# A change to a kernel

A Trainium2 kernel in Tile for eight cores. Each change is traced through the code before it is run; then its result is given, and at the end why.

## The inputs

From the reference program:

~~~python
D_MODEL = 1024
BATCH = 1
SEQ = 2048
DEPTH = 1
CHUNK = 64
WINDOW = 128
WIN_CHUNKS = WINDOW // CHUNK
A_HEADS = 8
A_KV_HEADS = 2
A_HEAD_DIM = 64
A_GROUP = A_HEADS // A_KV_HEADS
A_WIDTH = A_HEADS * A_HEAD_DIM
A_KV_WIDTH = A_KV_HEADS * A_HEAD_DIM
B_HEADS = 4
B_KEY_DIM = 64
B_VAL_DIM = 128
B_QK_WIDTH = B_HEADS * B_KEY_DIM
B_WIDTH = B_HEADS * B_VAL_DIM
B_GATE_RANK = 16
B_GATE_NORM = 16.0
N_BRANCHES = 2
RMS_EPS = 1e-6
NEG_INF = -1e30
SPLIT_SIZES = (A_WIDTH, A_KV_WIDTH, A_KV_WIDTH, A_WIDTH,
               B_QK_WIDTH, B_QK_WIDTH, B_WIDTH, B_WIDTH,
               B_GATE_RANK, N_BRANCHES * D_MODEL)
D_IN = (A_WIDTH + 2 * A_KV_WIDTH + A_WIDTH + 2 * B_QK_WIDTH + 2 * B_WIDTH
        + B_GATE_RANK + N_BRANCHES * D_MODEL)
kernel_name = "hybrid_swa_sink_gla_adaln"
_drawn_inputs = setup_float32
def setup_float32(seed: int = 0) -> dict:
    key = jax.random.key(0)
    ks = jax.random.split(key, 14)
    f32 = jnp.float32
    x = jax.random.normal(ks[0], (BATCH, SEQ, D_MODEL), f32)
    c = jax.random.normal(ks[1], (BATCH, D_MODEL), f32)
    ada_w = jax.random.normal(ks[2], (DEPTH, D_MODEL, 3 * D_MODEL), f32) * (0.5 * D_MODEL ** -0.5)
    ada_b = jax.random.normal(ks[3], (DEPTH, 3 * D_MODEL), f32) * 0.02
    norm_g = 1.0 + 0.02 * jax.random.normal(ks[4], (DEPTH, D_MODEL), f32)
    w_in = jax.random.normal(ks[5], (DEPTH, D_MODEL, D_IN), f32) * (D_MODEL ** -0.5)
    w_alpha = jax.random.normal(ks[6], (DEPTH, B_GATE_RANK, B_QK_WIDTH), f32) * (B_GATE_RANK ** -0.5)
    b_alpha = jax.random.normal(ks[7], (DEPTH, B_QK_WIDTH), f32) * 0.1
    sinks = jax.random.normal(ks[8], (DEPTH, A_HEADS), f32) * 0.5
    head_norm_g = 1.0 + 0.02 * jax.random.normal(ks[9], (DEPTH, B_VAL_DIM), f32)
    w_branch_a = jax.random.normal(ks[10], (DEPTH, A_WIDTH, D_MODEL), f32) * (A_WIDTH ** -0.5)
    w_branch_b = jax.random.normal(ks[11], (DEPTH, B_WIDTH, D_MODEL), f32) * (B_WIDTH ** -0.5)
    w_out = jax.random.normal(ks[12], (DEPTH, D_MODEL, D_MODEL), f32) * (D_MODEL ** -0.5)
    final_norm_g = 1.0 + 0.02 * jax.random.normal(ks[13], (D_MODEL,), f32)
    return {"x": x, "c": c, "ada_w": ada_w, "ada_b": ada_b, "norm_g": norm_g,
            "w_in": w_in, "w_alpha": w_alpha, "b_alpha": b_alpha, "sinks": sinks,
            "head_norm_g": head_norm_g, "w_branch_a": w_branch_a, "w_branch_b": w_branch_b,
            "w_out": w_out, "final_norm_g": final_norm_g}
def setup_float32(seed=0):
    import zlib
    import numpy as np
    out = dict(_drawn_inputs(seed))
    spreads = {}
    factors = {'ada_b': 5.238,
     'norm_g': 8.0,
     'b_alpha': 8.0,
     'sinks': 8.0,
     'head_norm_g': 29.23,
     'final_norm_g': 7.645}
    for name, (base, spread) in spreads.items():
        noise = np.random.default_rng([zlib.crc32(name.encode()), seed]).standard_normal(out[name].shape)
        drawn = base * np.exp(spread * noise) if base else spread * noise
        out[name] = __import__('jax').numpy.asarray(drawn.astype(out[name].dtype))
    for name, factor in factors.items():
        out[name] = (out[name] * factor).astype(out[name].dtype)
    return out
def setup_inputs():
    return {k: jnp.asarray(v).astype(jnp.bfloat16) for k, v in setup_float32(0).items()}
~~~

## The kernel

This version passes the check below.

~~~python
import numpy as np
import ml_dtypes
import concourse.bass as bass
from concourse import mybir
from concourse.libnrt import (
    get_dma_mask_from_physical,
    logical_to_physical_core_id,
    PhysicalAddress,
)
BF = mybir.dt.bfloat16
F32 = mybir.dt.float32
ACT = mybir.ActivationFunctionType
OP = mybir.AluOpType
AX = mybir.AxisListType
ET = mybir.EngineType
GROUPS = [list(range(8))]
def input_shard_spec():
    return {
        "ada_w": (None, None, ("core_a", "core_b", "hbm")),
        "ada_b": (None, ("core_a", "core_b", "hbm")),
    }
def _consts():
    bf = ml_dtypes.bfloat16
    ident = np.eye(128, dtype=np.float32)
    s = np.arange(128)
    same = (s[:, None] // 64) == (s[None, :] // 64)
    tri = ((s[:, None] > s[None, :]) & same).astype(np.float32)
    ind = (s[:, None] // 64 == np.arange(2)[None, :]).astype(np.float32)
    ind = np.concatenate([ind, np.ones((128, 2), np.float32)], axis=1)
    c1 = np.concatenate([ident, tri, ind], axis=1).astype(bf)
    q = np.arange(64)
    k = np.arange(128)
    dist = np.abs(q[:, None] + 64 - k[None, :]).astype(np.float32)
    slope = np.zeros((2, 64, 2, 2, 64), np.float32)
    for sd in range(2):
        for g in range(2):
            for hh in range(2):
                slope[sd, q, g, hh, q] = -(2.0 ** (-(g * 4 + hh * 2 + sd + 1)))
    bias = np.concatenate([np.concatenate([dist, dist], axis=0), slope.reshape(128, 256)], axis=1).astype(bf)
    rk = np.zeros((8, 16), np.float32)
    for r in range(8):
        rk[r, :8] = (np.arange(8) < r)
        rk[r, 8] = 1e32 if r == 0 else 0.0
    return c1, bias, rk
def kernel(tc, ins, outs):
    nc = tc.nc
    with tc.sbuf_pool(name="sb", bufs=1) as sb, tc.psum_pool(name="ps", bufs=4) as ps, \
            tc.tile_pool(name="dr", bufs=1, space=bass.MemoryType.DRAM) as dr:
        with tc.manual_schedule(engines={ET.PE, ET.Activation, ET.DVE, ET.SP}):
            _body(tc, nc, ins, outs, sb, ps, dr)
def _body(tc, nc, ins, outs, sb, ps, dr):
    x = ins["x"][0]
    out = outs[0][0]
    w_in = ins["w_in"][0].rearrange("(k p) n -> p k n", p=128)
    c1_np, bias_np, rk_np = _consts()
    c1_d = nc.inline_tensor(c1_np, "c1_const")
    bias_d = nc.inline_tensor(bias_np, "bias_const")
    rk_d = nc.inline_tensor(rk_np, "rk_const")
    def mm(name, shape=(128, 512), dt=F32):
        return ps.tile(list(shape), dt, tag="mm", name=name)
    def ax(name, shape=(128, 512), dt=F32):
        return ps.tile(list(shape), dt, tag="ax", name=name)
    SHARE = {"wG": "R0", "rbuf00": "R0", "wA": "R1", "rbuf01": "R1", "wGb": "R2", "rbuf10": "R2",
             "wQ": "R3", "rbuf11": "R3", "tz": "wB", "fin": "hT", "tgb": "tg", "prT": "adaw",
             "rs0": "lab", "rs1": "lab2", "osq1": "ed", "osq0": "kd", "m0": "pr"}
    def T(name, shape, dt=BF):
        return sb.tile(list(shape), dt, name=name, tag=SHARE.get(name, name))
    def after(inst, *names):
        for n in names:
            tc.add_manual_dep(inst.ins, n, mybir.DependencyInfo(mybir.DependencyClass.Sync, mybir.DependencyReason.DATA),
                              reason="keep the DMA queues short")
    nc.scalar.preload_act_table_set("natural_log_exp_and_others")
    cT = T("cT", [128, 8])
    nc.sync.dma_start(out=cT[:], in_=ins["c"][0].rearrange("(p k) -> p k", p=128))
    adaw = T("adaw", [128, 8, 384])
    aw = ins["ada_w"][0].rearrange("(p k) n -> p k n", p=128)
    for q in range(2):
        nc.scalar.dma_start(out=adaw[:, q * 4:q * 4 + 4, :], in_=aw[:, q * 4:q * 4 + 4, :])
    c1 = T("c1", [128, 260])
    ident = c1[:, 0:128]
    tri = c1[:, 128:256]
    ind = c1[:, 256:260]
    pid = nc.sync.partition_id()
    xt = T("xt", [128, 2, 1024])
    xh = T("xh", [64, 1024])
    nc.sync.dma_start(out=xt[:, 0, :], in_=x[bass.ds(pid * 256, 128), :])
    nc.sync.dma_start(out=xt[:, 1, :], in_=x[bass.ds(pid * 256 + 128, 128), :])
    adab = T("adab", [128, 3])
    nc.gpsimd.dma_start(out=adab[:], in_=ins["ada_b"][0].rearrange("(j p) -> p j", p=128))
    ng8 = T("ng8", [8, 128])
    nc.gpsimd.dma_start(out=ng8[:], in_=ins["norm_g"][0].rearrange("(k p) -> k p", p=128))
    wA = T("wA", [128, 8, 528])
    nc.sync.dma_start(out=c1[:], in_=c1_d[:])
    nc.sync.dma_start(out=xh[:], in_=x[bass.ds(((pid * 4 + 31) % 32) * 64, 64), :])
    nc.sync.dma_start(out=wA[:, 0:4, 272:528], in_=w_in[:, 0:4, 1536:1792])
    ones = T("ones", [128, 128])
    nc.vector.memset(ones[:], 1.0)
    eps = T("eps", [128, 1], F32)
    nc.vector.memset(eps[:], 1e-6)
    one = T("one", [128, 1], F32)
    nc.vector.memset(one[:], 1.0)
    zaT = T("zaT", [17, 256])
    nc.vector.memset(zaT[:], 1.0)
    pw = mm("pw", [128, 128])
    for i in range(46):
        nc.tensor.matmul(pw[:], ones[:], ones[:], start=True, stop=True)
    th = T("th", [128, 8])
    nc.scalar.activation(th[:], cT[:], ACT.Exp, scale=-1.0)
    cden = T("cden", [128, 8], F32)
    nc.vector.tensor_scalar(cden[:], th[:], 1.0, None, OP.add)
    nc.vector.reciprocal(cden[:], cden[:])
    cact = T("cact", [128, 8])
    nc.vector.tensor_tensor(cact[:], cT[:], cden[:], OP.mult)
    ssx = T("ssx", [128, 2, 3], F32)
    rsx = T("rsx", [128, 4], F32)
    junk = T("junk", [128, 1024])
    junk2 = T("junk2", [128, 1024])
    dg = T("dg", [128, 3, 2, 128])
    def sumsq(t):
        src = xt[:, t, :]
        nc.scalar.activation(junk[:, 0:512], src[:, 0:512], ACT.Square, accum_out=ssx[:, 0, t:t + 1])
        nc.vector.scalar_tensor_tensor(junk2[:, 0:512], src[:, 512:1024], 1.0, src[:, 512:1024], OP.mult, OP.mult,
                                       accum_out=ssx[:, 1, t:t + 1])
    def sumadd(t):
        nc.vector.tensor_tensor(rsx[:, t:t + 1], ssx[:, 0, t:t + 1], ssx[:, 1, t:t + 1], OP.add)
    def rstd(t):
        P = 64 if t == 2 else 128
        nc.scalar.activation(rsx[0:P, t:t + 1], rsx[0:P, t:t + 1], ACT.Ln, scale=1.0 / 1024, bias=eps[0:P, :])
        nc.scalar.activation(rsx[0:P, t:t + 1], rsx[0:P, t:t + 1], ACT.Exp, scale=-0.5)
    def diag(t):
        P = 64 if t == 2 else 128
        nc.vector.tensor_scalar(dg[0:P, t, 0, 0:P], ident[0:P, 0:P], rsx[0:P, t:t + 1], None, OP.mult)
        nc.vector.scalar_tensor_tensor(dg[0:P, t, 1, 0:P], ident[0:P, 0:P], rsx[0:P, t:t + 1], dg[0:P, t, 0, 0:P],
                                       OP.mult, OP.subtract)
    px = [ax(f"px{i}", [128, 2, 256]) for i in range(4)]
    pxh = mm("pxh", [128, 8, 64])
    def xtr(t):
        for k in range(8):
            if t == 2:
                dst, lhs, P = pxh[:, k, :], xh[:, k * 128:(k + 1) * 128], 64
            else:
                dst, lhs, P = px[k // 2][:, k % 2, t * 128:t * 128 + 128], xt[:, t, k * 128:(k + 1) * 128], 128
            nc.tensor.matmul(dst, lhs, dg[0:P, t, 0, 0:P], start=True, stop=False)
            nc.tensor.matmul(dst, lhs, dg[0:P, t, 1, 0:P], start=False, stop=True)
    pm = mm("pm", [128, 3])
    for k in range(8):
        for j in range(3):
            nc.tensor.matmul(pm[:, j:j + 1], adaw[:, k, j * 128:(j + 1) * 128], cact[:, k:k + 1],
                             start=(k == 0 and j == 0), stop=(k == 7), skip_group_check=True)
    sumsq(0)
    mrow = T("mrow", [128, 3], F32)
    mod_row = nc.vector.tensor_tensor(mrow[:], pm[:], adab[:], OP.add).ins.name
    mcol = T("mcol", [128, 8, 3], F32)
    with tc.collective(replica_groups=GROUPS, shared_outs=[mcol[:]], sems=1) as cc:
        inc = cc.remote_dma_broadcast_einops(mcol[:], mrow[:], remote_sem=cc.sems[0], repeat="R p f -> S p R f")
        cc.wait_inc(cc.sems[0], inc, acquire=[mcol[:]])
        sent = cc.last_trigger.ins.name
    pc = mm("pc", [128, 8], BF)
    nc.tensor.transpose(pc[:], ng8[:], ident[0:8, 0:8])
    ngc = T("ngc", [128, 8], F32)
    for i in range(26):
        nc.tensor.matmul(pw[:], ones[:], ones[:], start=True, stop=True)
    sumadd(0)
    rstd(0)
    nc.vector.tensor_copy(ngc[:], pc[:])
    sumsq(1)
    diag(0)
    sumadd(1)
    rstd(1)
    diag(1)
    xtr(0)
    xtr(1)
    loads = []
    def load(dst, src, eng=None):
        d = nc.sync.dma_start(out=dst, in_=src)
        after(d, loads[-2].ins.name if len(loads) > 3 else sent if len(loads) > 1 else mod_row)
        loads.append(d)
    wB = T("wB", [128, 8, 512])
    wQ = T("wQ", [128, 8, 512])
    wG = T("wG", [128, 8, 512])
    wqb = T("wqb", [128, 8, 256])
    wGb = T("wGb", [128, 8, 512])
    wZ = [T(f"wZ{i}", [128, 8, 512]) for i in range(4)]
    wa = T("wa", [128, 4, 1024])
    wb = T("wb", [128, 4, 1024])
    wo = T("wo", [128, 8, 1024])
    load(wA[:, :, 256:272], w_in[:, :, 2816:2832])
    load(wA[:, 4:8, 272:528], w_in[:, 4:8, 1536:1792])
    load(wA[:, :, 0:256], w_in[:, :, 512:768])
    load(wB[:], w_in[:, :, 1792:2304])
    load(wQ[:], w_in[:, :, 0:512])
    load(wG[:], w_in[:, :, 768:1280])
    load(wqb[:], w_in[:, :, 1280:1536])
    load(wGb[:], w_in[:, :, 2304:2816])
    for i in range(2):
        load(wZ[i][:], w_in[:, :, 2832 + i * 512: 2832 + (i + 1) * 512])
    walpha = T("walpha", [17, 256])
    pidg = nc.gpsimd.partition_id()
    rk = T("rk", [128, 16], F32)
    biasT = T("biasT", [128, 384])
    sk8 = T("sk8", [128, 8])
    ghead = T("ghead", [128, 1])
    fg = T("fg", [128, 512])
    for (d, s) in ((walpha[0:16, :], ins["w_alpha"][0]), (walpha[16:17, :], ins["b_alpha"][:, :]),
                   (rk[:], rk_d[bass.ds(pidg, 1), :].to_broadcast([128, 16])),
                   (sk8[:], ins["sinks"][:, :].to_broadcast([128, 8])),
                   (ghead[:], ins["head_norm_g"][0].rearrange("(p o) -> p o", o=1)),
                   (biasT[:], bias_d[:]),
                   (fg[0:64, :], ins["final_norm_g"][0:512].rearrange("(o n) -> o n", o=1).to_broadcast([64, 512])),
                   (fg[64:128, :], ins["final_norm_g"][512:1024].rearrange("(o n) -> o n", o=1).to_broadcast([64, 512]))):
        after(nc.gpsimd.dma_start(out=d, in_=s), sent)
    mflat = mcol[:].rearrange("p r j -> p (r j)")
    acol = T("acol", [128, 8], F32)
    nc.vector.scalar_tensor_tensor(acol[:], mflat[:, 8:16], 1.0, ngc[:], OP.add, OP.mult)
    hT = T("hT", [128, 8, 320])
    KS = (0, 2, 1, 3, 4, 6, 5, 7)
    for k in KS:
        dst, src = hT[:, k, 64:320], px[k // 2][:, k % 2, :]
        if k // 2 % 2:
            nc.scalar.activation(dst, src, ACT.Identity, scale=acol[:, k:k + 1], bias=mflat[:, k:k + 1])
        else:
            nc.vector.tensor_scalar(dst, src, acol[:, k:k + 1], mflat[:, k:k + 1], OP.mult, OP.add)
    def tok(t):
        return slice(64 + t * 128, 192 + t * 128)
    kb = T("kb", [128, 2, 256])
    zab = T("zab", [128, 2, 16])
    vb = T("vb", [128, 2, 512])
    pA = [mm(f"pA{t}", [128, 272]) for t in range(2)]
    for k in KS:
        for t in range(2):
            nc.tensor.matmul(pA[t][:], hT[:, k, tok(t)], wA[:, k, 256:528], start=(k == 0), stop=(k == 7))
    for t in range(2):
        nc.scalar.copy(zab[:, t, :], pA[t][:, 0:16])
        nc.scalar.copy(kb[:, t, :], pA[t][:, 16:272])
    nc.scalar.activation(junk[0:64, :], xh[:], ACT.Square, accum_out=rsx[0:64, 2:3])
    rstd(2)
    vo = T("vo", [128, 2, 128])
    ve = T("ve", [128, 2, 128])
    pV = mm("pV", [128, 3, 128])
    for t in range(2):
        for k in KS:
            nc.tensor.matmul(pV[:, t, :], hT[:, k, tok(t)], wA[:, k, 128:256], start=(k == 0), stop=(k == 7))
    gh8 = T("gh8", [128, 8])
    nc.vector.tensor_scalar(gh8[:], mflat[:, 16:24], 0.5, None, OP.mult)
    gdr = dr.tile([1024], BF, name="gdr")
    gbc = T("gbc", [128, 1024])
    nc.gpsimd.dma_start(out=gdr[:].rearrange("(b p) -> p b", p=128), in_=gh8[:])
    nc.gpsimd.dma_start(out=gbc[:], in_=gdr[:].rearrange("(o n) -> o n", o=1).to_broadcast([128, 1024]))
    pz = ax("pz", [16, 256], BF)
    for t in range(2):
        p = mm(f"pB{t}")
        for k in KS:
            nc.tensor.matmul(p[:], hT[:, k, tok(t)], wB[:, k, :], start=(k == 0), stop=(k == 7))
        if t == 0:
            diag(2)
            xtr(2)
            for tt in range(2):
                nc.tensor.transpose(pz[:, tt * 128:(tt + 1) * 128], zab[:, tt, :], ident)
            nc.vector.tensor_copy(zaT[0:16, :], pz[:])
            htmp = T("htmp", [128, 8, 64], F32)
            nc.vector.tensor_tensor(htmp[:], pxh[:], acol[:].unsqueeze(2).to_broadcast([128, 8, 64]), OP.mult)
            nc.vector.tensor_tensor(hT[:, :, 0:64], htmp[:], mflat[:, 0:8].unsqueeze(2).to_broadcast([128, 8, 64]), OP.add)
        nc.scalar.copy(vb[:, t, :], p[:])
    pl = ax("pl", [128, 2, 256])
    for t in range(2):
        nc.tensor.matmul(pl[:, t, :], zaT[:, t * 128:(t + 1) * 128], walpha[:], start=True, stop=True)
    lab = T("lab", [128, 2, 256], F32)
    nc.scalar.activation(lab[:], pl[:], ACT.Abs)
    nc.scalar.activation(lab[:], lab[:], ACT.Exp, scale=-1.0)
    nc.scalar.activation(lab[:], lab[:], ACT.Ln, bias=one[:])
    la = T("la", [128, 2, 256])
    nc.vector.scalar_tensor_tensor(la[:], pl[:], 0.0, lab[:], OP.min, OP.subtract)
    p = mm("pK", [128, 320])
    for k in KS:
        nc.tensor.matmul(p[:], wA[:, k, 0:128], hT[:, k, :], start=(k == 0), stop=(k == 7))
    kn = T("kn", [128, 320])
    kx = T("kx", [128, 320])
    nc.scalar.copy(kn[:], p[:])
    for g in range(2):
        nc.vector.tensor_copy(kx[(1 - g) * 64:(2 - g) * 64, :], kn[g * 64:(g + 1) * 64, :])
    for k in KS:
        nc.tensor.matmul(pV[0:64, 2, :], hT[:, k, 0:64], wA[:, k, 128:256], start=(k == 0), stop=(k == 7))
    nc.vector.tensor_copy(vo[:], pV[:, 0:2, :])
    nc.vector.tensor_copy(ve[64:128, :, :], pV[0:64, 0:2, :])
    nc.vector.tensor_copy(ve[0:64, 1, :], pV[64:128, 0, :])
    nc.vector.tensor_copy(ve[0:64, 0, :], pV[0:64, 2, :])
    pairs = T("pairs", [128, 128], F32)
    nc.vector.memset(pairs[:], 0.0)
    for a in range(2):
        for b in range(2):
            nc.vector.tensor_copy(pairs[a * 64:a * 64 + 64, b * 64:b * 64 + 64], ident[a * 64:a * 64 + 64, a * 64:a * 64 + 64])
    qa = T("qa", [128, 4, 4, 64])
    def qproj(jj):
        p = mm(f"pQ{jj}", [128, 2, 256])
        for j in range(2):
            for k in KS:
                nc.tensor.matmul(p[:, j, :], wQ[:, k, (jj * 2 + j) * 128:(jj * 2 + j + 1) * 128], hT[:, k, 64:320],
                                 start=(k == 0), stop=(k == 7))
        nc.scalar.activation(qa[:, :, jj * 2:jj * 2 + 2, :].rearrange("p c j q -> p j c q"),
                             p[:].rearrange("p j (c q) -> p j c q", c=4), ACT.Copy, scale=0.125)
    qproj(0)
    pe_ = ax("pe_", [128, 2, 256])
    for t in range(2):
        nc.tensor.matmul(pe_[:, t, :], tri, la[:, t, :], start=True, stop=True)
    ed = T("ed", [128, 2, 256])
    nc.scalar.activation(ed[:], pe_[:], ACT.Exp, scale=1.0 / 16)
    kd = T("kd", [128, 2, 256])
    nc.vector.tensor_tensor(kd[:], kb[:], ed[:], OP.mult)
    pd = ax("pd", [128, 2, 6])
    for g in range(2):
        for t in range(2):
            nc.tensor.matmul(pd[:, g, t * 2:t * 2 + 2], la[:, t, g * 128:(g + 1) * 128], ind[:, 0:2], start=True, stop=True)
        for t in range(2):
            nc.tensor.matmul(pd[:, g, 4:6], la[:, t, g * 128:(g + 1) * 128], ind[:, 2:4], start=(t == 0), stop=(t == 1))
    dec = T("dec", [128, 2, 6], F32)
    nc.scalar.activation(dec[:], pd[:], ACT.Exp, scale=1.0 / 16)
    sink = T("sink", [128, 4])
    for hh in range(2):
        r = slice(hh * 64, hh * 64 + 64)
        nc.vector.tensor_copy(sink[r, :].rearrange("p (s g) -> p g s", s=2),
                              sk8[r, :].rearrange("p (g j s) -> p g j s", g=2, j=2)[:, :, hh, :])
    dist = T("dist", [128, 4, 128])
    for c in range(4):
        nc.vector.tensor_copy(dist[:, c, :], biasT[:, 0:128])
    nc.vector.tensor_scalar(dist[:, 0, 0:64], biasT[:, 0:64], rk[:, 8:9], None, OP.add)
    qproj(1)
    sga = T("sga", [128, 4, 256])
    tg = T("tg", [128, 4, 256])
    sgb = T("sgb", [128, 4, 256])
    tgb = T("tgb", [128, 4, 256])
    def gatepair(w, s_, t_, jj, nm):
        p = mm(f"{nm}{jj}", [128, 2, 256])
        for j in range(2):
            for k in range(8):
                nc.tensor.matmul(p[:, j, :], w[:, k, (jj * 2 + j) * 128:(jj * 2 + j + 1) * 128],
                                 hT[:, k, 64:320], start=(k == 0), stop=(k == 7))
        nc.scalar.activation(t_[:, jj * 2:jj * 2 + 2, :], p[:], ACT.Tanh, scale=0.5)
        nc.vector.scalar_tensor_tensor(s_[:, jj * 2:jj * 2 + 2, :], t_[:, jj * 2:jj * 2 + 2, :], 1.0, p[:], OP.add, OP.mult)
    pkv = [ax("pkv0", [128, 2, 2, 128]), ax("pkv1", [128, 2, 2, 128])]
    for t in range(2):
        for hf in range(2):
            r = slice(hf * 64, hf * 64 + 64)
            for h in range(4):
                nc.tensor.matmul(pkv[hf][(h % 2) * 64:(h % 2) * 64 + 64, t, h // 2, :],
                                 kd[r, t, h * 64:(h + 1) * 64], vb[r, t, h * 128:(h + 1) * 128],
                                 start=True, stop=True)
    kv = T("kv", [128, 4, 2, 128], F32)
    for hf in range(2):
        nc.scalar.copy(kv[:].rearrange("p (t h) g v -> p h t (g v)", h=2)[:, hf, :, :],
                       pkv[hf][:].rearrange("p t g v -> p t (g v)"))
    send = T("send", [128, 2, 130])
    U = T("U", [128, 2, 128], F32)
    for c in range(1, 4):
        for g in range(2):
            nc.vector.scalar_tensor_tensor(
                send[:, g, 0:128] if c == 3 else U[:, g, :], kv[:, 0, g, :] if c == 1 else U[:, g, :],
                dec[:, g, c:c + 1], kv[:, c, g, :], OP.mult, OP.add)
    nc.vector.tensor_copy(send[:, :, 128:130], dec[:, :, 4:6])
    gat = T("gat", [128, 8, 260])
    with tc.collective(replica_groups=GROUPS, shared_outs=[gat[:]], sems=1) as cc:
        inc = cc.remote_dma_broadcast_einops(
            gat[:], send[:].rearrange("p g v -> p (g v)"), remote_sem=cc.sems[0], repeat="R p f -> S p R f")
        cc.wait_inc(cc.sems[0], inc, acquire=[gat[:]])
        sent = cc.last_trigger.ins.name
    for (d, s_) in ((wZ[2], w_in[:, :, 3856:4368]), (wZ[3], w_in[:, :, 4368:4880]),
                    (wa, ins["w_branch_a"][0].rearrange("(j d) n -> d j n", d=128)),
                    (wb, ins["w_branch_b"][0].rearrange("(j d) n -> d j n", d=128)),
                    (wo, ins["w_out"][0].rearrange("(k p) n -> p k n", p=128))):
        load(d[:], s_)
        if d is wZ[2]:
            after(loads[-1], sent)
    gatepair(wG, sga, tg, 0, "pGa")
    sc = [ax(f"sc{u}", [128, 4, 128]) for u in range(4)]
    for g in range(2):
        for sd in range(2):
            r = slice(sd * 64, sd * 64 + 64)
            nc.tensor.matmul(sc[sd * 2 + g][:], biasT[r, 128 + g * 128:256 + g * 128], dist[r, :, :], start=True, stop=False,
                             skip_group_check=True)
    for g in range(2):
        for c in range(4):
            for sd in range(2):
                r = slice(sd * 64, sd * 64 + 64)
                ksrc = kn if sd == g else kx
                nc.tensor.matmul(sc[sd * 2 + g][:, c, :], qa[r, c, g * 2:g * 2 + 2, :], ksrc[r, c * 64:c * 64 + 128],
                                 start=False, stop=True, skip_group_check=True)
    mx = T("mx", [128, 4, 4], F32)
    nm = T("nm", [128, 4, 4], F32)
    sm = T("sm", [128, 4, 4], F32)
    se = T("se", [128, 4, 4], F32)
    rd = T("rd", [128, 4, 4], F32)
    prn = T("pr", [128, 4, 4, 128])
    def softmax_max(u):
        nc.vector.tensor_reduce(mx[:, u, :], sc[u][:], AX.X, OP.max)
        nc.vector.tensor_scalar(nm[:, u, :], mx[:, u, :], sink[:, u:u + 1], -1.0, OP.max, OP.mult)
    def softmax_exp(u):
        for c in range(4):
            nc.scalar.activation(prn[:, u, c, :], sc[u][:, c, :], ACT.Exp, bias=nm[:, u, c:c + 1], accum_out=sm[:, u, c:c + 1])
        nc.scalar.activation(se[:, u, :], nm[:, u, :], ACT.Exp, bias=sink[:, u:u + 1])
    def scale_probs(a):
        nc.vector.tensor_tensor(rd[:, a:a + 2, :], sm[:, a:a + 2, :], se[:, a:a + 2, :], OP.add)
        nc.vector.reciprocal(rd[:, a:a + 2, :], rd[:, a:a + 2, :])
        for u in (a, a + 1):
            for c in range(4):
                nc.vector.tensor_scalar(prn[:, u, c, :], prn[:, u, c, :], rd[:, u, c:c + 1], None, OP.mult)
    for u in range(4):
        softmax_max(u)
    gv = gat[:].rearrange("p r (g v) -> p r g v", g=2)
    dm = T("dm", [128, 8, 2], F32)
    om = T("om", [128, 8], F32)
    nc.vector.tensor_scalar(om[:], rk[:, 0:8], -1.0, 1.0, OP.mult, OP.add)
    for g in range(2):
        nc.vector.tensor_tensor(dm[:, :, g], gv[:, :, g, 128], rk[:, 0:8], OP.mult)
        nc.vector.tensor_tensor(dm[:, :, g], dm[:, :, g], om[:], OP.add)
    S = T("S", [128, 2, 128], F32)
    for r in range(7):
        nc.vector.tensor_scalar(gv[:, r, :, 0:128], gv[:, r, :, 0:128], rk[:, r:r + 1], None, OP.mult)
    softmax_exp(0)
    softmax_exp(1)
    gatepair(wG, sga, tg, 1, "pGa")
    scale_probs(0)
    softmax_exp(2)
    qb = T("qb", [128, 2, 256])
    p = mm("pQb", [128, 2, 256])
    for g in range(2):
        for k in range(8):
            nc.tensor.matmul(p[:, g, :], wqb[:, k, g * 128:(g + 1) * 128], hT[:, k, 64:320], start=(k == 0), stop=(k == 7))
    nc.scalar.activation(qb[:], p[:], ACT.Copy, scale=0.125)
    softmax_exp(3)
    gatepair(wGb, sgb, tgb, 0, "pGb")
    gatepair(wGb, sgb, tgb, 1, "pGb")
    scale_probs(2)
    for r in range(1, 7):
        for g in range(2):
            nc.vector.scalar_tensor_tensor(S[:, g, :], gv[:, 0, g, 0:128] if r == 1 else S[:, g, :], dm[:, r, g:g + 1],
                                           gv[:, r, g, 0:128], OP.mult, OP.add)
    tz = T("tz", [128, 16, 256])
    def zm(i):
        p = mm(f"pZ{i}", [128, 2, 256])
        for j in range(2):
            b = i * 2 + j
            for k in range(8):
                nc.tensor.matmul(p[:, j, :], wZ[b // 4][:, k, (b % 4) * 128:(b % 4 + 1) * 128], hT[:, k, 64:320],
                                 start=(k == 0), stop=(k == 7))
        nc.scalar.activation(tz[:, i * 2:i * 2 + 2, :], p[:], ACT.Tanh, scale=0.5)
    zm(0)
    zm(1)
    prT = T("prT", [128, 4, 4, 128])
    for u in range(4):
        p = ax(f"pT{u}", [128, 4, 128], BF)
        for c in range(4):
            nc.tensor.transpose(p[:, c, :], prn[:, u, c, :], ident)
        nc.vector.tensor_copy(prT[:, u, :, :], p[:])
    zm(2)
    ya = T("ya", [128, 4, 256])
    py = [ax("py0", [128, 4, 128]), ax("py1", [128, 4, 128])]
    for c in range(4):
        vw = vo if c % 2 else ve
        for g in range(2):
            for sd in range(2):
                pdst = py[c // 2][sd * 64:sd * 64 + 64, g * 2:g * 2 + 2, (c % 2) * 64:(c % 2) * 64 + 64]
                nc.tensor.matmul(pdst, vw[:, c // 2, g * 64:(g + 1) * 64], prT[:, sd * 2 + g, c, :],
                                 start=True, stop=True)
    for t in range(2):
        nc.vector.scalar_tensor_tensor(ya[:, :, t * 128:(t + 1) * 128], py[t][:], 0.5, sga[:, :, t * 128:(t + 1) * 128],
                                       OP.mult, OP.mult)
    st = T("st", [128, 4, 2, 128], F32)
    stb = T("stb", [128, 4, 2, 128])
    for c in range(4):
        for g in range(2):
            prev = S[:, g, :] if c == 0 else st[:, c - 1, g, :]
            nc.vector.scalar_tensor_tensor(st[:, c, g, :], prev, dec[:, g, c:c + 1], kv[:, c, g, :], OP.mult, OP.add)
    for c in range(2):
        nc.scalar.copy(stb[:, c * 2:c * 2 + 2, :, :], st[:, c * 2:c * 2 + 2, :, :])
    zm(3)
    zm(4)
    po = [ax("po0", [128, 2, 256]), ax("po1", [128, 2, 256])]
    for c in range(4):
        for h in range(4):
            r = slice((h % 2) * 64, (h % 2) * 64 + 64)
            nc.tensor.matmul(po[h % 2][:, h // 2, c * 64:(c + 1) * 64], stb[r, c, h // 2, :],
                             qb[r, h // 2, c * 64:(c + 1) * 64], start=True, stop=True)
    osq = [T(f"osq{i}", [128, 2, 256]) for i in range(2)]
    for i in range(2):
        nc.scalar.activation(osq[i][:], po[i][:], ACT.Square)
    zm(5)
    pss = [ax(f"pss{i}", [128, 2, 256]) for i in range(2)]
    for i in range(2):
        nc.tensor.matmul(pss[i][:], ones[:], osq[i][:], start=True, stop=True)
    for k in range(8):
        nc.vector.tensor_tensor(wo[:, k, :], wo[:, k, :], gbc[:], OP.mult)
    nc.scalar.preload_act_table_set("natural_log_exp_and_others")
    gh = T("gh", [128, 1], F32)
    nc.vector.tensor_scalar(gh[:], ghead[:], 0.5, None, OP.mult)
    yb = T("yb", [128, 4, 256])
    sgbv = sgb[:].rearrange("p (a b) n -> p a b n", b=2)
    ybv = yb[:].rearrange("p (a b) n -> p a b n", b=2)
    for i in range(2):
        rs = T(f"rs{i}", [128, 2, 256], F32)
        nc.scalar.activation(rs[:], pss[i][:], ACT.Ln, scale=1.0 / 128, bias=eps[:])
        nc.scalar.activation(rs[:], rs[:], ACT.Exp, scale=-0.5)
        nc.vector.tensor_tensor(rs[:], rs[:], sgbv[:, :, i, :], OP.mult)
        nc.vector.scalar_tensor_tensor(ybv[:, :, i, :], po[i][:], gh[:], rs[:], OP.mult, OP.mult)
    zm(6)
    zm(7)
    nc.scalar.preload_act_table_set("natural_log_exp_and_others")
    mg = T("mg", [128, 8, 256])
    m0 = T("m0", [128, 2, 2, 512])
    def branch(nm_, w, y, t, i):
        p = mm(f"{nm_}{t}{i}", [128, 4, 128])
        for j in range(4):
            b = i * 4 + j
            for k in range(4):
                nc.tensor.matmul(p[:, j, :], w[:, k, b * 128:(b + 1) * 128], y[:, k, t * 128:(t + 1) * 128],
                                 start=(k == 0), stop=(k == 3))
        return p
    def bra(t, i):
        p = branch("pa", wa, ya, t, i)
        nc.vector.scalar_tensor_tensor(m0[:, t, i, :].rearrange("p (j n) -> p j n", j=4),
                                       tz[:, i * 4:i * 4 + 4, t * 128:(t + 1) * 128], 1.0, p[:], OP.add, OP.mult)
    def brb(t, i):
        p = branch("pb", wb, yb, t, i)
        m1 = sb.tile([128, 4, 128], BF, name="m1", tag="m1", bufs=2)
        nc.vector.scalar_tensor_tensor(m1[:], tz[:, 8 + i * 4:12 + i * 4, t * 128:(t + 1) * 128], 1.0, p[:], OP.add, OP.mult)
        nc.vector.tensor_tensor(mg[:, i * 4:i * 4 + 4, t * 128:(t + 1) * 128], m0[:, t, i, :].rearrange("p (j n) -> p j n", j=4),
                                m1[:], OP.add)
    fin = T("fin", [128, 4, 512])
    rbuf = [T(f"rbuf{q // 2}{q % 2}", [128, 7, 512]) for q in range(4)]
    ssf = T("ssf", [128, 4], F32)
    rsf = T("rsf", [128, 4], F32)
    po_ = [None] * 4
    def outproj(q, mid=None):
        p = mm(f"pO{q}")
        po_[q] = p
        t, o = q // 2, (q % 2) * 64
        for hf in range(2):
            nc.tensor.matmul(p[hf * 64:hf * 64 + 64, :], ident[:, o:o + 64], xt[:, t, hf * 512:hf * 512 + 512], start=True, stop=False)
        for k in range(8):
            if k == 2 and mid is not None:
                mid()
            for hf in range(2):
                nc.tensor.matmul(p[hf * 64:hf * 64 + 64, :], mg[:, k, q * 64:q * 64 + 64], wo[:, k, hf * 512:hf * 512 + 512],
                                 start=False, stop=(k == 7))
        nc.scalar.activation(junk[:, 0:512], p[:], ACT.Square, accum_out=ssf[:, q:q + 1])
    def finish(cc, q):
        pp = ax(f"pp{q}", [128, 1])
        nc.tensor.matmul(pp[:], pairs[:], ssf[:, q:q + 1], start=True, stop=True)
        nc.scalar.activation(rsf[:, q:q + 1], pp[:], ACT.Ln, scale=1.0 / 1024, bias=eps[:])
        nc.scalar.activation(rsf[:, q:q + 1], rsf[:, q:q + 1], ACT.Exp, scale=-0.5)
        nc.vector.scalar_tensor_tensor(fin[:, q, :], po_[q][:], rsf[:, q:q + 1], fg[:], OP.mult, OP.mult)
        orow = out[:, :].rearrange("(r q t) n -> q t r n", r=8, q=4)
        for arm in tc.SwitchCoreId([ET.Pool, ET.SP], n=128):
            r = arm.logical % 8
            if r == 0:
                if q == 0:
                    cc.wait_entry_barrier(synchronizes=[])
                for hf in range(2):
                    n = slice(hf * 512, hf * 512 + 512)
                    nc.gpsimd.dma_start(out=orow[q, :, 0, n], in_=fin[hf * 64:hf * 64 + 64, q, :])
                for b, (lo, hi) in enumerate(((1, 4), (4, 8))):
                    tot = 0
                    for rr in range(lo, hi):
                        src = logical_to_physical_core_id(arm.logical + rr, arm.node_id_4)
                        tot += bin(get_dma_mask_from_physical(src, int(arm) % 128)).count("1")
                    cc.wait_inc(cc.sems[q * 2 + b], tot, acquire=[rbuf[q][:, lo - 1:hi - 1, :]])
                    for hf in range(2):
                        n = slice(hf * 512, hf * 512 + 512)
                        nc.sync.dma_start(out=orow[q, :, lo:hi, n], in_=rbuf[q][hf * 64:hf * 64 + 64, lo - 1:hi - 1, :])
            else:
                dst = logical_to_physical_core_id(arm.logical - r, arm.node_id_4)
                pa_ = PhysicalAddress.from_phys(dst, node_id=arm.node_id_4)
                cc.remote_dma(rbuf[q][:, r - 1, :], fin[:, q, :], remote_sem=cc.sems[q * 2 + r // 4], pid=pa_.pnc, routing_id=pa_.rid,
                              dma_engine_mask=get_dma_mask_from_physical(int(arm) % 128, dst))
    with tc.collective(replica_groups=GROUPS, shared_outs=[b[:] for b in rbuf], sems=8) as cc:
        bra(0, 0)
        bra(0, 1)
        bra(1, 0)
        brb(0, 0)
        brb(0, 1)
        bra(1, 1)
        outproj(0)
        brb(1, 0)
        finish(cc, 0)
        outproj(1)
        brb(1, 1)
        finish(cc, 1)
        outproj(2)
        outproj(3, mid=lambda: finish(cc, 2))
        finish(cc, 3)
~~~

## The check

Each version is built for the chip and then run in the instruction-level simulator with its race detector on. The run must end, and the outputs must be finite and agree with the reference within bounds. A version can fail by a data race, a semaphore race, a deadlock, NaN or inf, wrong values, a read of memory that it has not written, or a refusal by the build. The simulator fills memory that was never written with NaN and refuses most reads of bytes that still belong to an earlier tile. Tile gives a tile its slot at its first write; tiles of one tag take their slots in the order in which the code first writes them, while other ready work may be reordered; a deadlock over slots is found when the kernel is built. The race detector takes semaphore waits and drains, with what follows from them, as order. Queue order serves between TensorE's matmuls and transposes, except in the row-tile case below; on another engine it does not order a compute instruction's write after an earlier compute instruction's read, whatever the distance. It also counts as data races, when nothing orders them, two engines on one PSUM bank and 32-partition quadrant, reads included; two matmuls from different row tiles of one tiling mode into one bank and quadrant; and two Pool instructions in which different Q7 cores both read or both write the same 16 partitions, the cores being counted from each operand's start partition. A wait on an engine's compute instruction covers its earlier compute instructions. Most reads of SBUF or PSUM bytes last written under another tensor's name are refused, padding included.

## Change 1, to the kernel above

~~~diff
--- before.py
+++ after.py
@@ -60,8 +60,8 @@
         return ps.tile(list(shape), dt, tag="mm", name=name)
     def ax(name, shape=(128, 512), dt=F32):
         return ps.tile(list(shape), dt, tag="ax", name=name)
-    SHARE = {"wG": "R0", "rbuf00": "R0", "wA": "R1", "rbuf01": "R1", "wGb": "R2", "rbuf10": "R2",
-             "wQ": "R3", "rbuf11": "R3", "tz": "wB", "fin": "hT", "tgb": "tg", "prT": "adaw",
+    SHARE = {"wG": "R0", "arr": "R0", "rbuf0": "R0", "wA": "R1", "rbuf1": "R1", "wGb": "R2", "rbuf2": "R2",
+             "wQ": "R3", "rbuf3": "R3", "tz": "wB", "rbuf4": "gat", "tgb": "tg", "prT": "adaw",
              "rs0": "lab", "rs1": "lab2", "osq1": "ed", "osq0": "kd", "m0": "pr"}
     def T(name, shape, dt=BF):
         return sb.tile(list(shape), dt, name=name, tag=SHARE.get(name, name))
@@ -101,6 +101,7 @@
     nc.vector.memset(one[:], 1.0)
     zaT = T("zaT", [17, 256])
     nc.vector.memset(zaT[:], 1.0)
+    pidv = nc.vector.partition_id()
     pw = mm("pw", [128, 128])
     for i in range(46):
         nc.tensor.matmul(pw[:], ones[:], ones[:], start=True, stop=True)
@@ -156,19 +157,19 @@
         cc.wait_inc(cc.sems[0], inc, acquire=[mcol[:]])
         sent = cc.last_trigger.ins.name
     pc = mm("pc", [128, 8], BF)
-    nc.tensor.transpose(pc[:], ng8[:], ident[0:8, 0:8])
     ngc = T("ngc", [128, 8], F32)
     for i in range(26):
         nc.tensor.matmul(pw[:], ones[:], ones[:], start=True, stop=True)
     sumadd(0)
+    sumsq(1)
     rstd(0)
-    nc.vector.tensor_copy(ngc[:], pc[:])
-    sumsq(1)
+    sumadd(1)
     diag(0)
-    sumadd(1)
     rstd(1)
     diag(1)
     xtr(0)
+    nc.tensor.transpose(pc[:], ng8[:], ident[0:8, 0:8])
+    nc.vector.tensor_copy(ngc[:], pc[:])
     xtr(1)
     loads = []
     def load(dst, src, eng=None):
@@ -200,14 +201,16 @@
     biasT = T("biasT", [128, 384])
     sk8 = T("sk8", [128, 8])
     ghead = T("ghead", [128, 1])
-    fg = T("fg", [128, 512])
+    fg = {n: T(f"fg{n}", [128, 8 * n]) for n in (64, 32)}
     for (d, s) in ((walpha[0:16, :], ins["w_alpha"][0]), (walpha[16:17, :], ins["b_alpha"][:, :]),
                    (rk[:], rk_d[bass.ds(pidg, 1), :].to_broadcast([128, 16])),
                    (sk8[:], ins["sinks"][:, :].to_broadcast([128, 8])),
                    (ghead[:], ins["head_norm_g"][0].rearrange("(p o) -> p o", o=1)),
                    (biasT[:], bias_d[:]),
-                   (fg[0:64, :], ins["final_norm_g"][0:512].rearrange("(o n) -> o n", o=1).to_broadcast([64, 512])),
-                   (fg[64:128, :], ins["final_norm_g"][512:1024].rearrange("(o n) -> o n", o=1).to_broadcast([64, 512]))):
+                   ) + tuple(
+                       (fg[n][b * n:(b + 1) * n, :],
+                        ins["final_norm_g"][b * 8 * n:(b + 1) * 8 * n].rearrange("(o n) -> o n", o=1).to_broadcast([n, 8 * n]))
+                       for n in (64, 32) for b in range(128 // n)):
         after(nc.gpsimd.dma_start(out=d, in_=s), sent)
     mflat = mcol[:].rearrange("p r j -> p (r j)")
     acol = T("acol", [128, 8], F32)
@@ -284,11 +287,12 @@
     nc.vector.tensor_copy(ve[64:128, :, :], pV[0:64, 0:2, :])
     nc.vector.tensor_copy(ve[0:64, 1, :], pV[64:128, 0, :])
     nc.vector.tensor_copy(ve[0:64, 0, :], pV[0:64, 2, :])
-    pairs = T("pairs", [128, 128], F32)
-    nc.vector.memset(pairs[:], 0.0)
-    for a in range(2):
-        for b in range(2):
-            nc.vector.tensor_copy(pairs[a * 64:a * 64 + 64, b * 64:b * 64 + 64], ident[a * 64:a * 64 + 64, a * 64:a * 64 + 64])
+    fold = {}
+    for n in (64, 32):
+        fold[n] = T(f"fold{n}", [128, 128], F32)
+        for a in range(128 // n):
+            for b in range(128 // n):
+                nc.gpsimd.tensor_copy(fold[n][a * n:a * n + n, b * n:b * n + n], ident[a * n:a * n + n, a * n:a * n + n])
     qa = T("qa", [128, 4, 4, 64])
     def qproj(jj):
         p = mm(f"pQ{jj}", [128, 2, 256])
@@ -401,19 +405,12 @@
         nc.vector.reciprocal(rd[:, a:a + 2, :], rd[:, a:a + 2, :])
         for u in (a, a + 1):
             for c in range(4):
-                nc.vector.tensor_scalar(prn[:, u, c, :], prn[:, u, c, :], rd[:, u, c:c + 1], None, OP.mult)
+                if a == 0:
+                    nc.vector.tensor_scalar(prn[:, u, c, :], prn[:, u, c, :], rd[:, u, c:c + 1], None, OP.mult)
+                else:
+                    nc.scalar.activation(prn[:, u, c, :], prn[:, u, c, :], ACT.Copy, scale=rd[:, u, c:c + 1])
     for u in range(4):
         softmax_max(u)
-    gv = gat[:].rearrange("p r (g v) -> p r g v", g=2)
-    dm = T("dm", [128, 8, 2], F32)
-    om = T("om", [128, 8], F32)
-    nc.vector.tensor_scalar(om[:], rk[:, 0:8], -1.0, 1.0, OP.mult, OP.add)
-    for g in range(2):
-        nc.vector.tensor_tensor(dm[:, :, g], gv[:, :, g, 128], rk[:, 0:8], OP.mult)
-        nc.vector.tensor_tensor(dm[:, :, g], dm[:, :, g], om[:], OP.add)
-    S = T("S", [128, 2, 128], F32)
-    for r in range(7):
-        nc.vector.tensor_scalar(gv[:, r, :, 0:128], gv[:, r, :, 0:128], rk[:, r:r + 1], None, OP.mult)
     softmax_exp(0)
     softmax_exp(1)
     gatepair(wG, sga, tg, 1, "pGa")
@@ -429,28 +426,40 @@
     gatepair(wGb, sgb, tgb, 0, "pGb")
     gatepair(wGb, sgb, tgb, 1, "pGb")
     scale_probs(2)
+    gv = gat[:].rearrange("p r (g v) -> p r g v", g=2)
+    dm = T("dm", [128, 8, 2], F32)
+    nc.vector.tensor_copy(dm[:], gv[:, :, :, 128])
+    arr = T("arr", [128, 8, 2, 128], F32)
+    nc.gpsimd.memset(arr[:, 0, :, :], 0.0)
+    nc.gpsimd.tensor_copy(arr[:, 1, :, :], gv[:, 0, :, 0:128])
     for r in range(1, 7):
         for g in range(2):
-            nc.vector.scalar_tensor_tensor(S[:, g, :], gv[:, 0, g, 0:128] if r == 1 else S[:, g, :], dm[:, r, g:g + 1],
-                                           gv[:, r, g, 0:128], OP.mult, OP.add)
+            nc.vector.scalar_tensor_tensor(arr[:, r + 1, g, :], arr[:, r, g, :], dm[:, r, g:g + 1], gv[:, r, g, 0:128],
+                                           OP.mult, OP.add)
+    st = T("st", [128, 4, 2, 128], F32)
+    stb = T("stb", [128, 4, 2, 128])
+    for c in range(4):
+        for g in range(2):
+            prev = arr[:, bass.ds(pidv, 1), g, :].rearrange("p o v -> p (o v)") if c == 0 else st[:, c - 1, g, :]
+            nc.vector.scalar_tensor_tensor(st[:, c, g, :], prev, dec[:, g, c:c + 1], kv[:, c, g, :], OP.mult, OP.add)
+    for c in range(2):
+        nc.scalar.copy(stb[:, c * 2:c * 2 + 2, :, :], st[:, c * 2:c * 2 + 2, :, :])
     tz = T("tz", [128, 16, 256])
-    def zm(i):
-        p = mm(f"pZ{i}", [128, 2, 256])
-        for j in range(2):
-            b = i * 2 + j
+    def zm(t, i):
+        p = mm(f"pZ{t}{i}", [128, 4, 128])
+        for j in range(4):
             for k in range(8):
-                nc.tensor.matmul(p[:, j, :], wZ[b // 4][:, k, (b % 4) * 128:(b % 4 + 1) * 128], hT[:, k, 64:320],
-                                 start=(k == 0), stop=(k == 7))
-        nc.scalar.activation(tz[:, i * 2:i * 2 + 2, :], p[:], ACT.Tanh, scale=0.5)
-    zm(0)
-    zm(1)
+                nc.tensor.matmul(p[:, j, :], wZ[i][:, k, j * 128:(j + 1) * 128], hT[:, k, tok(t)], start=(k == 0), stop=(k == 7))
+        nc.scalar.activation(tz[:, i * 4:i * 4 + 4, t * 128:(t + 1) * 128], p[:], ACT.Tanh, scale=0.5)
+    zm(0, 0)
+    zm(0, 1)
     prT = T("prT", [128, 4, 4, 128])
     for u in range(4):
         p = ax(f"pT{u}", [128, 4, 128], BF)
         for c in range(4):
             nc.tensor.transpose(p[:, c, :], prn[:, u, c, :], ident)
         nc.vector.tensor_copy(prT[:, u, :, :], p[:])
-    zm(2)
+    zm(0, 2)
     ya = T("ya", [128, 4, 256])
     py = [ax("py0", [128, 4, 128]), ax("py1", [128, 4, 128])]
     for c in range(4):
@@ -463,16 +472,6 @@
     for t in range(2):
         nc.vector.scalar_tensor_tensor(ya[:, :, t * 128:(t + 1) * 128], py[t][:], 0.5, sga[:, :, t * 128:(t + 1) * 128],
                                        OP.mult, OP.mult)
-    st = T("st", [128, 4, 2, 128], F32)
-    stb = T("stb", [128, 4, 2, 128])
-    for c in range(4):
-        for g in range(2):
-            prev = S[:, g, :] if c == 0 else st[:, c - 1, g, :]
-            nc.vector.scalar_tensor_tensor(st[:, c, g, :], prev, dec[:, g, c:c + 1], kv[:, c, g, :], OP.mult, OP.add)
-    for c in range(2):
-        nc.scalar.copy(stb[:, c * 2:c * 2 + 2, :, :], st[:, c * 2:c * 2 + 2, :, :])
-    zm(3)
-    zm(4)
     po = [ax("po0", [128, 2, 256]), ax("po1", [128, 2, 256])]
     for c in range(4):
         for h in range(4):
@@ -482,7 +481,7 @@
     osq = [T(f"osq{i}", [128, 2, 256]) for i in range(2)]
     for i in range(2):
         nc.scalar.activation(osq[i][:], po[i][:], ACT.Square)
-    zm(5)
+    zm(0, 3)
     pss = [ax(f"pss{i}", [128, 2, 256]) for i in range(2)]
     for i in range(2):
         nc.tensor.matmul(pss[i][:], ones[:], osq[i][:], start=True, stop=True)
@@ -500,9 +499,6 @@
         nc.scalar.activation(rs[:], rs[:], ACT.Exp, scale=-0.5)
         nc.vector.tensor_tensor(rs[:], rs[:], sgbv[:, :, i, :], OP.mult)
         nc.vector.scalar_tensor_tensor(ybv[:, :, i, :], po[i][:], gh[:], rs[:], OP.mult, OP.mult)
-    zm(6)
-    zm(7)
-    nc.scalar.preload_act_table_set("natural_log_exp_and_others")
     mg = T("mg", [128, 8, 256])
     m0 = T("m0", [128, 2, 2, 512])
     def branch(nm_, w, y, t, i):
@@ -523,66 +519,81 @@
         nc.vector.scalar_tensor_tensor(m1[:], tz[:, 8 + i * 4:12 + i * 4, t * 128:(t + 1) * 128], 1.0, p[:], OP.add, OP.mult)
         nc.vector.tensor_tensor(mg[:, i * 4:i * 4 + 4, t * 128:(t + 1) * 128], m0[:, t, i, :].rearrange("p (j n) -> p j n", j=4),
                                 m1[:], OP.add)
-    fin = T("fin", [128, 4, 512])
-    rbuf = [T(f"rbuf{q // 2}{q % 2}", [128, 7, 512]) for q in range(4)]
-    ssf = T("ssf", [128, 4], F32)
-    rsf = T("rsf", [128, 4], F32)
-    po_ = [None] * 4
+    passes = ((0, 64), (64, 64), (128, 64), (192, 32), (224, 32))
+    fin = [T(f"fin{q}", [128, 8 * n]) for q, (_, n) in enumerate(passes)]
+    rbuf = [T(f"rbuf{q}", [128, 7, 8 * n]) for q, (_, n) in enumerate(passes)]
+    ssf = T("ssf", [128, 5], F32)
+    rsf = T("rsf", [128, 5], F32)
+    pos = [None] * 5
+    def prefill(q):
+        o, n = passes[q]
+        w = 8 * n
+        pos[q] = ax(f"pO{q}", [128, w])
+        for b in range(128 // n):
+            nc.scalar.copy(pos[q][b * n:(b + 1) * n, :], xt[o % 128:o % 128 + n, o // 128, b * w:(b + 1) * w])
     def outproj(q, mid=None):
-        p = mm(f"pO{q}")
-        po_[q] = p
-        t, o = q // 2, (q % 2) * 64
-        for hf in range(2):
-            nc.tensor.matmul(p[hf * 64:hf * 64 + 64, :], ident[:, o:o + 64], xt[:, t, hf * 512:hf * 512 + 512], start=True, stop=False)
+        o, n = passes[q]
+        w = 8 * n
         for k in range(8):
-            if k == 2 and mid is not None:
+            if k == 3 and mid is not None:
                 mid()
-            for hf in range(2):
-                nc.tensor.matmul(p[hf * 64:hf * 64 + 64, :], mg[:, k, q * 64:q * 64 + 64], wo[:, k, hf * 512:hf * 512 + 512],
-                                 start=False, stop=(k == 7))
-        nc.scalar.activation(junk[:, 0:512], p[:], ACT.Square, accum_out=ssf[:, q:q + 1])
-    def finish(cc, q):
-        pp = ax(f"pp{q}", [128, 1])
-        nc.tensor.matmul(pp[:], pairs[:], ssf[:, q:q + 1], start=True, stop=True)
-        nc.scalar.activation(rsf[:, q:q + 1], pp[:], ACT.Ln, scale=1.0 / 1024, bias=eps[:])
-        nc.scalar.activation(rsf[:, q:q + 1], rsf[:, q:q + 1], ACT.Exp, scale=-0.5)
-        nc.vector.scalar_tensor_tensor(fin[:, q, :], po_[q][:], rsf[:, q:q + 1], fg[:], OP.mult, OP.mult)
-        orow = out[:, :].rearrange("(r q t) n -> q t r n", r=8, q=4)
+            for b in range(128 // n):
+                nc.tensor.matmul(pos[q][b * n:(b + 1) * n, :], mg[:, k, o:o + n], wo[:, k, b * w:(b + 1) * w],
+                                 start=False, stop=(k == 7), skip_group_check=True, tile_position=(0, b * n))
+        nc.scalar.activation(junk[:, 0:w], pos[q][:], ACT.Square, accum_out=ssf[:, q:q + 1])
+    def finish(cc, q0, q1, fold):
+        pp = mm(f"pp{q0}", [128, q1 - q0])
+        nc.tensor.matmul(pp[:], fold[:], ssf[:, q0:q1], start=True, stop=True)
+        nc.scalar.activation(rsf[:, q0:q1], pp[:], ACT.Ln, scale=1.0 / 1024, bias=eps[:])
+        nc.scalar.activation(rsf[:, q0:q1], rsf[:, q0:q1], ACT.Exp, scale=-0.5)
+        for q in range(q0, q1):
+            nc.vector.scalar_tensor_tensor(fin[q][:], pos[q][:], rsf[:, q:q + 1], fg[passes[q][1]][:], OP.mult, OP.mult)
         for arm in tc.SwitchCoreId([ET.Pool, ET.SP], n=128):
             r = arm.logical % 8
-            if r == 0:
-                if q == 0:
-                    cc.wait_entry_barrier(synchronizes=[])
-                for hf in range(2):
-                    n = slice(hf * 512, hf * 512 + 512)
-                    nc.gpsimd.dma_start(out=orow[q, :, 0, n], in_=fin[hf * 64:hf * 64 + 64, q, :])
-                for b, (lo, hi) in enumerate(((1, 4), (4, 8))):
+            for q in range(q0, q1):
+                o, n = passes[q]
+                w = 8 * n
+                if r == 0:
+                    if q == 0:
+                        cc.wait_entry_barrier(synchronizes=[])
+                    rows = out[:, :].rearrange("(r t) n -> t r n", r=8)[o:o + n, :, :]
+                    for b in range(128 // n):
+                        nc.gpsimd.dma_start(out=rows[:, 0, b * w:(b + 1) * w], in_=fin[q][b * n:(b + 1) * n, :])
                     tot = 0
-                    for rr in range(lo, hi):
+                    for rr in range(1, 8):
                         src = logical_to_physical_core_id(arm.logical + rr, arm.node_id_4)
                         tot += bin(get_dma_mask_from_physical(src, int(arm) % 128)).count("1")
-                    cc.wait_inc(cc.sems[q * 2 + b], tot, acquire=[rbuf[q][:, lo - 1:hi - 1, :]])
-                    for hf in range(2):
-                        n = slice(hf * 512, hf * 512 + 512)
-                        nc.sync.dma_start(out=orow[q, :, lo:hi, n], in_=rbuf[q][hf * 64:hf * 64 + 64, lo - 1:hi - 1, :])
-            else:
-                dst = logical_to_physical_core_id(arm.logical - r, arm.node_id_4)
-                pa_ = PhysicalAddress.from_phys(dst, node_id=arm.node_id_4)
-                cc.remote_dma(rbuf[q][:, r - 1, :], fin[:, q, :], remote_sem=cc.sems[q * 2 + r // 4], pid=pa_.pnc, routing_id=pa_.rid,
-                              dma_engine_mask=get_dma_mask_from_physical(int(arm) % 128, dst))
-    with tc.collective(replica_groups=GROUPS, shared_outs=[b[:] for b in rbuf], sems=8) as cc:
+                    cc.wait_inc(cc.sems[q], tot, acquire=[rbuf[q][:]])
+                    for b in range(128 // n):
+                        nc.sync.dma_start(out=rows[:, 1:8, b * w:(b + 1) * w], in_=rbuf[q][b * n:(b + 1) * n, :, :])
+                else:
+                    dst = logical_to_physical_core_id(arm.logical - r, arm.node_id_4)
+                    pa_ = PhysicalAddress.from_phys(dst, node_id=arm.node_id_4)
+                    cc.remote_dma(rbuf[q][:, r - 1, :], fin[q][:], remote_sem=cc.sems[q], pid=pa_.pnc, routing_id=pa_.rid,
+                                  dma_engine_mask=get_dma_mask_from_physical(int(arm) % 128, dst))
+    with tc.collective(replica_groups=GROUPS, shared_outs=[b[:] for b in rbuf], sems=5) as cc:
+        zm(1, 0)
         bra(0, 0)
         bra(0, 1)
-        bra(1, 0)
+        prefill(0)
+        prefill(1)
         brb(0, 0)
         brb(0, 1)
+        bra(1, 0)
         bra(1, 1)
         outproj(0)
+        outproj(1)
+        zm(1, 1)
+        nc.scalar.preload_act_table_set("natural_log_exp_and_others")
+        finish(cc, 0, 2, fold[64])
+        zm(1, 2)
+        zm(1, 3)
+        nc.scalar.preload_act_table_set("natural_log_exp_and_others")
         brb(1, 0)
-        finish(cc, 0)
-        outproj(1)
         brb(1, 1)
-        finish(cc, 1)
+        for q in (2, 3, 4):
+            prefill(q)
         outproj(2)
-        outproj(3, mid=lambda: finish(cc, 2))
-        finish(cc, 3)
+        outproj(3, mid=lambda: finish(cc, 2, 3, fold[64]))
+        outproj(4, mid=lambda: finish(cc, 3, 4, fold[32]))
+        finish(cc, 4, 5, fold[32])
~~~

### Trace

1. The diff, hunk by hunk.
 - SHARE: R0 now carries wG, arr, rbuf0. R1, R2 and R3 end in rbuf1, rbuf2 and rbuf3. rbuf4 follows gat. fin leaves hT. tz still follows wB.
 - `pidv` is a DVE register.
 - The `pc` transpose and the `sumsq(1)`/`sumadd(1)` calls move.
 - `fg` becomes two tiles, for n = 64 and 32.
 - `pairs` becomes `fold[64]` and `fold[32]`, built on Pool.
 - `scale_probs(2)` goes to ScalarE.
 - The masks `om` and `S` go; `arr` holds eight prefix states, and `st`/`stb` move earlier.
 - `zm(i)` becomes `zm(t, i)`, with four blocks of one 128-token half.
 - The tail has five passes, `prefill` into ax PSUM, `finish` over a range with pp in mm, and five semaphores instead of eight. The calls are reordered.

2. Space. arr takes 8*2*128*4 = 8192 bytes, equal to wG. rbuf0 takes 7168. rbuf4 takes 7*256*2 = 3584, under gat's 4160. New bytes per partition: the fins 3*1024 + 2*512 = 4096, fg +512, fold 1024 against pairs 512, less S at 1024. Growth is about 4 KiB. The big tiles with these additions come to roughly 202,000 bytes, against about 212,992 usable. It fits.

3. The early reorder. `rstd(0)` still follows `sumadd(0)`. `diag(0)` follows `rstd(0)`, and `diag(1)` follows `rstd(1)`. `ngc` is still copied from `pc` before `acol`. junk and junk2 are only scratch outputs. Closed.

4. Prefix states. arr[0] = 0 and arr[1] = gat rank 0. At r = 1, arr[2] = arr[1]*dm[1] + gat[1]; at r = 6, arr[7] = arr[6]*dm[6] + gat[6]. Core p reads `arr[:, bass.ds(pidv, 1), g, :]`, the state after ranks 0 to p-1. Core 0 reads zeros, core 3 ranks 0 to 2, core 7 ranks 0 to 6. All eight entries are written first under arr's name. The mask is not needed. Values close.

5. Do the Pool fold copies meet the check's Q7 rule? `fold[64]` with a = 0 starts at partition 0, so core 2 reads ident partitions 32-47. `fold[32]` with a = 1 starts at 32, so core 0 reads the same partitions. The destinations are different tiles and the source is only read, so no data dependence calls for a wait between them. By the check's wording this pair is a possible data race. Whether the detector flags two reads depends on how literally that sentence is applied; it stays open as a second candidate.

6. `scale_probs(2)` on ScalarE: Copy with a [128,1] scale, in place on prn. rd is fp32 and written by DVE beforehand. Legal, and the transposes of prn come later. Closed.

7. tz coverage. `zm(t, i)` writes `tz[:, i * 4:i * 4 + 4, t * 128:(t + 1) * 128]`. Before the tail the calls are zm(0,0), zm(0,1), zm(0,2), zm(0,3), so blocks 0 to 15 are written for tokens 0-127 only. In the tail the order is:
 - zm(1,0): blocks 0-3, tokens 128-255
 - bra(0,0), bra(0,1), the prefills, brb(0,0), brb(0,1)
 - bra(1,0), bra(1,1)
 - outproj(0), outproj(1)
 - zm(1,1), then later zm(1,2), zm(1,3), brb(1,0), brb(1,1)

8. Does every reader of tz come after its writer? bra reads `tz[:, i * 4:i * 4 + 4, t * 128:(t + 1) * 128]`.
 - bra(0,0) reads blocks 0-3 and bra(0,1) blocks 4-7, first half: written.
 - brb(0,0) reads 8-11 and brb(0,1) 12-15, first half: written by zm(0,2) and zm(0,3).
 - bra(1,0) reads 0-3, second half: written by zm(1,0).
 - bra(1,1) reads blocks 4-7, tokens 128-255. The only writer is zm(1,1), two outprojs later in the code.
 - brb(1,0) and brb(1,1) follow zm(1,2) and zm(1,3): written.

9. Can a reorder save bra(1,1)? PE, Activation and DVE are under `manual_schedule`. Dependencies are tracked from accesses in code order, so the read of tz in bra(1,1) cannot depend on a write that is traced later; that Tanh is instead a write after this read. The read therefore finds bytes that tz has not written. tz holds the slot of wB (both 8192 bytes). Block 4's second half sits at bytes 4*512 + 256 to 4*512 + 511, where `load(wB[:], ...)` put weights. The check refuses most reads of bytes last written under another tensor's name. This is met on every schedule.

10. The prefill. `nc.scalar.copy(pos[q]...)` writes x into PSUM, and the matmuls all use `start=False`. The Trainium skill's PSUM page says ScalarE writes do not set the written bits, and that a `first_mm` matmul clears them over the whole bank on the quadrants it writes. When the prefills begin, the four ax slots last held po0, po1, pss0 and pss1. Each pss bank had one full-width start matmul, so its 512 columns are set. Each po bank had eight 64-column matmuls, each with `start=True`; after the last (c = 3, h//2 = 1) only columns 448-511 are set.

11. Can the passes avoid the po banks? pO0 and pO1 are live together, and later pO2, pO3 and pO4 are live together. If the first two took the pss banks, at least one of the later three would still land in a po bank. There the k = 0 matmul overwrites x where the bit is clear, and the residual is lost. That gives wrong values, but only after step 9's point: outproj(0) comes after bra(1,1) in the code, and the comparison follows the run.

12. Remaining tail. finish(0,2) reads ssf columns 0-1, written by both Squares; then columns 2, 3 and 4 in turn. Each of the five semaphores gets one wait, with the total over seven senders. The pp tiles in mm make no slot cycle: pO4 needs a released slot, and fin 0 and 1 come earlier in code. The (0, b*n) column positions match the output start partitions. Closed.

13. Ranking. The read of tz by bra(1,1) before zm(1,1) is certain on every schedule and stops the run. The lost residual needs the run to end. The Pool pair of step 5 would come earlier in time, but stays open. The forecast is a refused read of bytes that still belong to wB.

Verdict before the run: it reads memory that it has not written, or goes out of bounds (chance of passing: 2 in 100).

### Result

The version read memory that it had not written, or went out of bounds.

~~~text
concourse.bass_interp.WorkerFailure: Worker process crashed during simulation: 1 (exit code 1), 2 (exit code 1), 3 (exit code 1), 4 (exit code 1), 5 (exit code 1), 6 (exit code 1), 7 (exit code 1), 8 (exit code 1)
Worker 1 raised RuntimeError: Attempt to read data for sbuf tensor tz_827 (id: 89) accessed memory that's potentially conflicting with
- wB_308 (line 67, id: 29)
(The other workers' errors are in this exception's `raised`, and on stderr.)
~~~

## Trying a fix

Step 9 found it: worker 1 refuses `tz_827`, whose slot still holds `wB_308`, because `bra(1, 1)` precedes `zm(1, 1)`. The repair swaps that order. Steps 10 and 11 name the hidden fault, so an identity matmul with `start=True` replaces the ScalarE copy in `prefill`.

~~~diff
--- before.py
+++ after.py
@@ -531,5 +531,6 @@
         pos[q] = ax(f"pO{q}", [128, w])
         for b in range(128 // n):
-            nc.scalar.copy(pos[q][b * n:(b + 1) * n, :], xt[o % 128:o % 128 + n, o // 128, b * w:(b + 1) * w])
+            nc.tensor.matmul(pos[q][b * n:(b + 1) * n, :], ident[:, o % 128:o % 128 + n], xt[:, o // 128, b * w:(b + 1) * w],
+                             start=True, stop=False, skip_group_check=True, tile_position=(0, b * n))
     def outproj(q, mid=None):
         o, n = passes[q]
@@ -581,8 +582,8 @@
         brb(0, 1)
         bra(1, 0)
-        bra(1, 1)
         outproj(0)
         outproj(1)
         zm(1, 1)
+        bra(1, 1)
         nc.scalar.preload_act_table_set("natural_log_exp_and_others")
         finish(cc, 0, 2, fold[64])
~~~

`bra(1, 1)` now reads blocks 4-7 after their second half is written, and only `brb(1, 1)` needs its result. Each identity matmul clears and sets the bits of its own quadrants, so the eight later matmuls add to x whatever the bank held. No tile or PSUM slot is added. The main risk left is the pair of Pool copies of `ident` from step 5, which the detector may report; a smaller one is an unseen ordering fault in the new tail. Chance of passing: 62 in 100.

The patched version passed the check.

The run confirms that both hunks together pass the check (the patched version was not run on a chip). The call move cures the refused read; by the code, moving `zm(1, 1)` ahead of `bra(1, 1)` would serve too (not run). The `prefill` hunk was never tested alone, so no run showed the fault that it removes. This hunk gives up the change's ScalarE prefill and puts that work on TensorE; the other gives up the place of `bra(1, 1)` before the first two output passes.

## Why change 1 failed

The deciding rule is the check's: most reads of bytes last written under another tensor's name are refused. The code orders a read only behind writes traced before it, so a Tanh traced later becomes a write after the read. Before the change `zm(0)` to `zm(7)` wrote all 16 blocks for all 256 tokens ahead of the first `bra`, so the slot shared with `wB` did no harm.

By the code a chip would be harmed too: weights would stand in for the gate's Tanh in `m0` and then `mg` (not run).

The trace in hindsight. Steps 7 to 9 decided it, by the real cause; their block numbers and byte offsets recount correctly. Step 1 wrongly calls `S` a mask: it held the running state, and `om` with the products by `rk` did the masking. On step 11's "That gives wrong values": the failing run stopped before any comparison, and the patched version no longer seeds PSUM from ScalarE. For a chip the doubt is well founded: the Trainium skill says that a matmul without the first-matmul flag overwrites ScalarE data where an earlier first matmul left the bit clear. Step 5's doubt, two Pool cores reading the same `ident` partitions, stands unchanged in the patched version and was not reported there. The 202,000-byte total in step 2 was given without its sum; the patched version was built, so space did not fail.

To carry over. When a producer loop is re-split and its calls are interleaved with consumers, list for each consumer call the exact blocks and tokens it reads and find their writer earlier in the code. Do this above all when the tile shares a slot with an older one.
